# A change to a kernel

A Trainium2 kernel in Tile for eight cores. Each change is traced through the code before it is run; then its result is given, and at the end why.

## The inputs

From the reference program:

~~~python
D_MODEL = 1024
BATCH = 1
SEQ = 1024
DEPTH = 1
N_MIXERS = 2
N_META = 16
CHUNK = 64
FRONT_PAD = CHUNK - N_META
MLSTM_HEADS = 4
MLSTM_DQK = 128
MLSTM_DV = 256
GLA_HEADS = 4
GLA_DK = 128
GLA_DV = 256
GLA_GATE_RANK = 16
GLA_TAU = 16.0
N_GROUPS = 4
EXPERTS_PER_GROUP = 8
N_EXPERTS = N_GROUPS * EXPERTS_PER_GROUP
TOP_K = 2
D_EXPERT = 512
MOE_BLOCK = 128
DEEPNORM_ALPHA = (2.0 * DEPTH) ** 0.25
DEEPNORM_BETA = (8.0 * DEPTH) ** -0.25
LN_EPS = 1e-5
NEG = -1e30
kernel_name = "hybrid_mlstm_gla_hier_moe_deepnorm"
~~~

The reference program's inputs, by name, type and shape, before any split over the cores:

~~~text
x: bfloat16 [1, 1024, 1024]
meta_tokens: bfloat16 [16, 1024]
l0_w_in: bfloat16 [1024, 3080]
l0_b_gates: bfloat16 [8]
l0_head_norm_w: bfloat16 [1024]
l0_w_out: bfloat16 [1024, 1024]
l0_ln1_g: bfloat16 [1024]
l0_ln1_b: bfloat16 [1024]
l0_w_group: bfloat16 [1024, 4]
l0_b_group: bfloat16 [4]
l0_w_router: bfloat16 [1024, 32]
l0_b_router: bfloat16 [32]
l0_w_gate: bfloat16 [32, 1024, 512]
l0_w_up: bfloat16 [32, 1024, 512]
l0_w_down: bfloat16 [32, 512, 1024]
l0_ln2_g: bfloat16 [1024]
l0_ln2_b: bfloat16 [1024]
l1_w_in: bfloat16 [1024, 3088]
l1_w_gate_up: bfloat16 [16, 512]
l1_b_gate: bfloat16 [512]
l1_head_norm_w: bfloat16 [1024]
l1_w_out: bfloat16 [1024, 1024]
l1_ln1_g: bfloat16 [1024]
l1_ln1_b: bfloat16 [1024]
l1_w_group: bfloat16 [1024, 4]
l1_b_group: bfloat16 [4]
l1_w_router: bfloat16 [1024, 32]
l1_b_router: bfloat16 [32]
l1_w_gate: bfloat16 [32, 1024, 512]
l1_w_up: bfloat16 [32, 1024, 512]
l1_w_down: bfloat16 [32, 512, 1024]
l1_ln2_g: bfloat16 [1024]
l1_ln2_b: bfloat16 [1024]
~~~

## The kernel

This version passes the check below.

~~~python
import concourse.bass as bass
import concourse.tile as tile
from concourse import mybir
from concourse.replica_groups import PhysicalAddress, get_dma_mask_from_physical, logical_to_physical_core_id
from concourse.kernels.custom_comms.mesh import (
    tile_mesh_allgather_device,
    tile_mesh_alltoall_device,
    tile_mesh_einops_device,
)
DT = mybir.dt
ALU = mybir.AluOpType
ACTF = mybir.ActivationFunctionType
AX = mybir.AxisListType
BF = DT.bfloat16
F32 = DT.float32
GROUPS = [list(range(8))]
ALPHA = 2.0 ** 0.25
EPS = 1e-5
BIG = 1e30
OOB = 32768
D = 1024
NB = 8
def input_shard_spec():
    return {}
def kernel(tc, ins, outs):
    nc = tc.nc
    out = outs[0]
    pv, psc = nc.vector.partition_id(), nc.scalar.partition_id()
    psy = nc.sync.partition_id()
    V, S, G, PE = nc.vector, nc.scalar, nc.gpsimd, nc.tensor
    def ts(out, in0, s1, op0, s2=None, op1=None, eng=None):
        kw = {} if op1 is None else {"op1": op1}
        return (eng or V).tensor_scalar(out, in0, s1, s2, op0, **kw)
    def stt(out, in0, s, in1, op0, op1, **kw):
        return V.scalar_tensor_tensor(out, in0, s, in1, op0, op1, **kw)
    x = ins["x"][0]
    w_in = ins["l0_w_in"].rearrange("(k p) c -> p k c", p=128)
    from contextlib import ExitStack
    with ExitStack() as st:
        ent = st.enter_context
        ET = mybir.EngineType
        ent(tc.manual_schedule(engines={ET.PE, ET.DVE, ET.Activation}))
        cst = ent(tc.sbuf_pool(name="cst", bufs=1))
        wts = ent(tc.sbuf_pool(name="wts", bufs=1))
        dram = ent(tc.tile_pool(name="dram", bufs=1, space=bass.MemoryType.DRAM))
        ps = ent(tc.psum_pool(name="ps", bufs=1))
        def mm(shape=(128, 512), dt=F32, name="mm"):
            return ps.tile(list(shape), dt, name=name, tag="mm", bufs=5)
        def tp(shape, dt=BF, name="tp"):
            return ps.tile(list(shape), dt, name=name, tag="tp", bufs=2)
        def sm(shape, name="sm"):
            return ps.tile(list(shape), F32, name=name, tag="sm", bufs=1)
        hall = dram.tile([1024, D], BF, name="hall")
        part = [dram.tile([1024, 512], BF, name=f"part{n}") for n in range(2)]
        zb = cst.tile([128, 512], BF, name="zb")
        V.memset(zb[:], 0.0)
        def keep_warm(n, lhsT, rhs):
            pd = mm(name="warm")
            for _ in range(n):
                PE.matmul(pd[:lhsT.shape[-1], :], lhsT=lhsT, rhs=rhs, start=True, stop=True)
        keep_warm(6, zb[:, 0:128], zb[:])
        identf = cst.tile([128, 128], F32, name="identf")
        G.memset(identf[:], 1.0)
        G.affine_select(out=identf[:], in_=identf[:], pattern=[[-1, 128]], compare_op=ALU.is_equal, fill=0.0, base=0, channel_multiplier=1)
        ident = cst.tile([128, 128], BF, name="ident")
        V.tensor_copy(ident[:], identf[:])
        upf = cst.tile([128, 128], F32, name="upf")
        G.memset(upf[:], 1.0)
        G.affine_select(out=upf[:], in_=upf[:], pattern=[[1, 128]], compare_op=ALU.is_ge, fill=0.0, base=0, channel_multiplier=-1)
        upb = cst.tile([128, 128], BF, name="upb")
        V.tensor_copy(upb[:], upf[:])
        mneg = cst.tile([128, 128], F32, name="mneg")
        G.memset(mneg[:], 0.0)
        G.affine_select(out=mneg[:], in_=mneg[:], pattern=[[1, 128]], compare_op=ALU.is_ge, fill=BIG, base=0, channel_multiplier=-1)
        onesf = cst.tile([128, 128], F32, name="onesf")
        G.memset(onesf[:], 1.0)
        onesb = cst.tile([128, 128], BF, name="onesb")
        V.memset(onesb[:], 1.0)
        grp = cst.tile([128, 32], F32, name="grp")
        G.iota(grp[:], pattern=[[1, 4], [0, 8]], base=0, channel_multiplier=0, allow_small_or_imprecise_dtypes=True)
        eid = cst.tile([128, 8, 4], F32, name="eid")
        G.iota(eid[:], pattern=[[1, 8], [8, 4]], base=0, channel_multiplier=0, allow_small_or_imprecise_dtypes=True)
        iota128 = cst.tile([128, 128], BF, name="iota128")
        G.iota(iota128[:], pattern=[[1, 128]], base=1, channel_multiplier=0, allow_small_or_imprecise_dtypes=True)
        infa = cst.tile([128, 8, 4, 5], BF, name="infa")
        infb = cst.tile([128, 8, 4, 5], BF, name="infb")
        for c in range(2):
            G.iota(infa[:, :, :, c], pattern=[[128, 8], [0, 4]], base=-OOB * c, channel_multiplier=0, allow_small_or_imprecise_dtypes=True)
            G.iota(infb[:, :, :, c], pattern=[[0, 8], [0, 4]], base=0, channel_multiplier=1, allow_small_or_imprecise_dtypes=True)
        empty = cst.tile([1, 5], BF, name="empty")
        G.memset(empty[:], 0.0)
        G.memset(empty[:, 1:2], float(OOB))
        steps = cst.tile([128, 7], F32, name="steps")
        G.iota(steps[:], pattern=[[128, 7]], base=128, channel_multiplier=0, allow_small_or_imprecise_dtypes=True)
        nhalf = cst.tile([128, 1], F32, name="nhalf")
        V.memset(nhalf[:], -0.5)
        wg = [wts.tile([128, 8, 512], BF, name=f"wg{g}") for g in range(3)]
        wu = [wts.tile([128, 8, 512], BF, name=f"wu{g}") for g in range(3)]
        wd = [wts.tile([128, 4, 1024], BF, name=f"wd{g}") for g in range(1)]
        wout = wts.tile([128, 8, 1024], BF, name="wout")
        xown = wts.tile([128, 1024], BF, name="xown")
        lnv = wts.tile([128, 4, 1024], BF, name="lnv")
        wr = wts.tile([128, 8, 40], BF, name="wr")
        V.memset(wr[:, :, 4:8], 0.0)
        rb = wts.tile([128, 40], BF, name="rb")
        V.memset(rb[:, 4:8], -BIG)
        gb1 = wts.tile([16, 128], BF, name="gb1")
        queue = []
        def after(bi, name):
            tc.add_manual_dep(getattr(bi, 'ins', bi), name, mybir.DependencyInfo(mybir.DependencyClass.Sync, mybir.DependencyReason.DATA), reason="paced load")
        def bulk(o, i, gate=None):
            bi = nc.sync.dma_start(out=o, in_=i)
            if len(queue) >= 2:
                after(bi, queue[-2])
            if gate is not None:
                after(bi, gate.ins.name)
            queue.append(bi.ins.name)
        def halves(t, src, gate=None):
            n = t.shape[1] // 2
            src = src.rearrange("o (k p) f -> p (o k) f", p=128)
            bulk(t[:, 0:n, :], src[:, 0:n, :], gate)
            bulk(t[:, n:2 * n, :], src[:, n:2 * n, :], gate)
        def load_expert(g, tg, tu, td, gate=None):
            e = bass.ds(psy + 8 * g, 1)
            halves(tg, ins["l0_w_gate"][e], gate)
            halves(tu, ins["l0_w_up"][e])
            if td is not None:
                load_down(g, td)
        def load_down(g, td, gate=None):
            halves(td, ins["l0_w_down"][bass.ds(psy + 8 * g, 1)], gate)
        snd = cst.tile([64, 8, 256], BF, name="snd")
        rcv = cst.tile([64, 8, 256], BF, name="rcv")
        with tc.sbuf_pool(name="mix", bufs=1) as mx:
            wk = mx.tile([128, 8, 128], BF, name="wk")
            wq = mx.tile([128, 8, 128], BF, name="wq")
            wv = mx.tile([128, 8, 264], BF, name="wv")
            wo = mx.tile([128, 8, 256], BF, name="wo")
            xm = mx.tile([16, 1024], BF, name="xm")
            bg = mx.tile([128, 8], BF, name="bg")
            hnw = mx.tile([128, 256], BF, name="hnw")
            pg_ = G.partition_id()
            hc, hcy, hcg = psc // 2, psy // 2, pg_ // 2
            xts = [mx.tile([128, 1024], BF, name="xt", tag=f"xt{j}") for j in range(NB)]
            nc.sync.dma_start(out=wv[:, :, 256:264], in_=w_in[:, :, 3072:3080])
            S.dma_start(out=wv[:, :, 0:256], in_=w_in[:, :, bass.ds(hc * 256 + 1024, 256)])
            S.preload_act_table_set("natural_log_exp_and_others")
            nc.sync.dma_start(out=xts[0][:], in_=x[0:128, :])
            nc.sync.dma_start(out=xm[:], in_=ins["meta_tokens"][:, :])
            for j in range(1, NB):
                nc.sync.dma_start(out=xts[j][:], in_=x[j * 128:(j + 1) * 128, :])
            nc.sync.dma_start(out=wq[:], in_=w_in[:, :, bass.ds(hcy * 128, 128)])
            nc.sync.dma_start(out=wk[:], in_=w_in[:, :, bass.ds(hcy * 128 + 512, 128)])
            nc.sync.dma_start(out=wo[:], in_=w_in[:, :, bass.ds(hcy * 256 + 2048, 256)])
            G.dma_start(out=bg[:], in_=ins["l0_b_gates"][:].partition_broadcast(128))
            G.dma_start(out=hnw[:], in_=ins["l0_head_norm_w"][bass.ds(hcg * 256, 256)].partition_broadcast(128))
            nc.sync.dma_start(out=wr[:, :, 0:4], in_=ins["l0_w_group"].rearrange("(k p) n -> p k n", p=128))
            nc.sync.dma_start(out=wr[:, :, 8:40], in_=ins["l0_w_router"].rearrange("(k p) n -> p k n", p=128))
            G.dma_start(out=rb[:, 0:4], in_=ins["l0_b_group"][:].partition_broadcast(128))
            G.dma_start(out=rb[:, 8:40], in_=ins["l0_b_router"][:].partition_broadcast(128))
            G.dma_start(out=gb1[0:8, :], in_=ins["l0_ln1_g"].rearrange("(k p) -> k p", p=128))
            G.dma_start(out=gb1[8:16, :], in_=ins["l0_ln1_b"].rearrange("(k p) -> k p", p=128))
            bulk(xown[:], x[bass.ds(psy * 128, 128), :])
            wo_d = ins["l0_w_out"].rearrange("(k p) n -> p k n", p=128)
            for q in range(4):
                bulk(wout[:, 2 * q:2 * q + 2, :], wo_d[:, 2 * q:2 * q + 2, :])
            for i, n in enumerate(["l0_ln1_g", "l0_ln1_b"]):
                bulk(lnv[:, i, :], ins[n][:].partition_broadcast(128))
            load_expert(0, wg[0], wu[0], wd[0])
            load_expert(1, wg[1], wu[1], None)
            hnf = mx.tile([128, 256], F32, name="hnf")
            sel3 = mx.tile([27, 9], F32, name="sel3")
            V.tensor_tensor(sel3[:], identf[:27, 0:9], identf[:27, 9:18], ALU.add)
            V.tensor_tensor(sel3[:], sel3[:], identf[:27, 18:27], ALU.add)
            selb = mx.tile([27, 9, 128], BF, name="selb")
            S.copy(selb[:], sel3[:].unsqueeze(2).to_broadcast([27, 9, 128]))
            voff = (pv % 2) * 64
            sel = mx.tile([128, 2, 64], F32, name="sel")
            V.tensor_copy(sel[:], identf[:, bass.ds(voff, 64)].unsqueeze(1).to_broadcast([128, 2, 64]))
            G.tensor_scalar(hnf[:], hnw[:], 0.5, None, ALU.mult)
            xT = mx.tile([128, 8, 1040], BF, name="xT")
            xTm = mx.tile([128, 8, 512], BF, name="xTm")
            voffg = (pg_ % 2) * 64
            vext = mx.tile([128, 9, 257], BF, name="vext")
            V.memset(vext[:, :, 256:257], 1.0)
            gall = mx.tile([128, 9, 8], F32, name="gall")
            V.memset(gall[:, 0, :], 0.0)
            bgf = mx.tile([128, 8], F32, name="bgf")
            def vproj(b):
                n = 16 if b == 0 else 128
                off = 0 if b == 0 else 16 + (b - 1) * 128
                pv_ = mm([128, 264])
                for k in range(8):
                    PE.matmul(pv_[:n, :], lhsT=xT[:, k, off:off + n], rhs=wv[:, k, :], start=(k == 0), stop=(k == 7))
                S.copy(vext[:n, b, 0:256], pv_[:n, 0:256])
                V.tensor_copy(gall[:n, b, :], pv_[:n, 256:264])
            def xtrans(j):
                pt = tp([128, 8, 128])
                for k in range(8):
                    PE.transpose(pt[:, k, :], xts[j][:, k * 128:(k + 1) * 128], ident[:])
                o = 16 + j * 128
                V.tensor_copy(xT[:, 0:4, o:o + 128], pt[:, 0:4, :])
                S.copy(xT[:, 4:8, o:o + 128], pt[:, 4:8, :])
                V.tensor_copy(xTm[:, :, j * 64:(j + 1) * 64], xT[:, :, bass.ds(voff + o, 64)])
            xtrans(0)
            pt = tp([128, 8, 16])
            for k in range(8):
                PE.transpose(pt[:, k, :], xm[:, k * 128:(k + 1) * 128], ident[:16, :16])
            V.tensor_copy(xT[:, :, 0:16], pt[:])
            xtrans(1)
            vproj(0)
            for j in range(1, NB):
                vproj(j)
                if j + 1 < NB:
                    xtrans(j + 1)
            pgt8 = tp([128, 16])
            PE.transpose(pgt8[:], gb1[:], ident[:16, :16])
            gb8 = wts.tile([128, 16], F32, name="gb8")
            S.copy(gb8[:], pgt8[:])
            wrg = wts.tile([128, 8, 40], F32, name="wrg")
            wrb = wts.tile([128, 8, 40], F32, name="wrb")
            G.tensor_tensor(wrg[:], wr[:], gb8[:, 0:8].unsqueeze(2).to_broadcast([128, 8, 40]), ALU.mult)
            G.tensor_tensor(wrb[:], wr[:], gb8[:, 8:16].unsqueeze(2).to_broadcast([128, 8, 40]), ALU.mult)
            wsum = wts.tile([128, 80], F32, name="wsum")
            xh = wts.tile([128, 1024], BF, name="xh")
            xl = wts.tile([128, 1024], BF, name="xl")
            og = mx.tile([128, 4, 256], F32, name="og")
            xs = og[:].rearrange("p a b -> p (a b)")
            G.tensor_scalar(xs, xown[:], ALPHA, None, ALU.mult)
            G.tensor_copy(xh[:], xs)
            G.tensor_tensor(xl[:], xs, xh[:], ALU.subtract)
            vproj(NB)
            vh = pv // 2
            kT = mx.tile([128, 1040], BF, name="kT")
            qT = mx.tile([128, 512], BF, name="qT")
            def kproj(c0, c1):
                pk = mm()
                for k in range(8):
                    PE.matmul(pk[:, 0:c1 - c0], lhsT=wk[:, k, :], rhs=xT[:, k, c0:c1], start=(k == 0), stop=(k == 7))
                S.copy(kT[:, c0:c1], pk[:, 0:c1 - c0])
            V.tensor_copy(bgf[:], bg[:])
            V.tensor_tensor(gall[:], gall[:], bgf[:].unsqueeze(1).to_broadcast([128, 9, 8]), ALU.add)
            li = mx.tile([128, 9], F32, name="li")
            z = mx.tile([128, 9], F32, name="z")
            V.tensor_copy(z[:], gall[:, :, bass.ds(vh + 4, 1)].squeeze(2))
            az = mx.tile([128, 9], F32, name="az")
            stt(az[:], z[:], -1.0, z[:], ALU.mult, ALU.max)
            V.tensor_copy(li[:], gall[:, :, bass.ds(vh, 1)].squeeze(2))
            S.activation(az[:], az[:], ACTF.Exp, scale=-1.0)
            S.activation(az[:], az[:], ACTF.Ln, bias=1.0)
            S.preload_act_table_set("exp_and_others")
            pq = mm()
            for k in range(8):
                PE.matmul(pq[:], lhsT=wq[:, k, :], rhs=xTm[:, k, :], start=(k == 0), stop=(k == 7))
            S.mul(qT[:], pq[:], 128.0 ** -0.5)
            lf = mx.tile([128, 9], F32, name="lf")
            stt(lf[:], z[:], 0.0, az[:], ALU.min, ALU.subtract)
            ts(lf[:, 0:1], lf[:, 0:1], upf[:, 15:16], ALU.mult)
            lpre = mx.tile([128, 9], F32, name="lpre")
            V.tensor_tensor_scan(lpre[:], onesf[:, 0:9], lf[:], 0.0, ALU.mult, ALU.add)
            V.tensor_tensor(lpre[:], lpre[:], lf[:], ALU.subtract)
            pb = sm([128, 9])
            PE.matmul(pb[:], lhsT=upf[:], rhs=lf[:], start=True, stop=False)
            PE.matmul(pb[:], lhsT=onesf[:], rhs=lpre[:], start=False, stop=True)
            a = mx.tile([128, 9], F32, name="a")
            bcum = mx.tile([128, 9], F32, name="bcum")
            V.tensor_tensor(a[:], li[:], pb[:], ALU.subtract)
            pcs = mx.tile([128, 3, 9], BF, name="pcs")
            rem = mx.tile([128, 9], F32, name="rem")
            V.tensor_copy(pcs[:, 0, :], a[:])
            V.tensor_tensor(rem[:], a[:], pcs[:, 0, :], ALU.subtract)
            V.tensor_copy(pcs[:, 1, :], rem[:])
            V.tensor_tensor(pcs[:, 2, :], rem[:], pcs[:, 1, :], ALU.subtract)
            V.tensor_copy(bcum[:], pb[:])
            V.tensor_reduce(wsum[:, 0:40], wrg[:].rearrange("p k n -> p n k"), AX.X, ALU.add)
            V.tensor_reduce(wsum[:, 40:80], wrb[:].rearrange("p k n -> p n k"), AX.X, ALU.add)
            kproj(0, 512)
            pa27 = tp([27, 128])
            PE.transpose(pa27[:], pcs[:].rearrange("p a b -> p (a b)"), ident[:])
            a27 = mx.tile([27, 128], BF, name="a27")
            V.tensor_copy(a27[:], pa27[:])
            md = mx.tile([128, 8, 64], F32, name="md")
            G.tensor_tensor(md[:], a[:, 1:9].unsqueeze(2).to_broadcast([128, 8, 64]), mneg[:, bass.ds(voffg, 64)].unsqueeze(1).to_broadcast([128, 8, 64]), ALU.subtract)
            kproj(1024, 1040)
            pms = sm([128, 16])
            PE.matmul(pms[:], lhsT=selb[:, 0, :], rhs=a27[:, 0:16], start=True, stop=True)
            M = mx.tile([128, 1040], F32, name="M")
            V.tensor_tensor_scan(M[:, 0:16], zb[:, 0:16], pms[:], 0.0, ALU.add, ALU.max)
            for c in range(2):
                pa = mm()
                for i in range(4):
                    PE.matmul(pa[:, i * 128:(i + 1) * 128], lhsT=selb[:, 1 + 4 * c + i, :], rhs=a27[:], start=True, stop=True)
                V.tensor_tensor_scan(M[:, 16 + 512 * c:528 + 512 * c], zb[:], pa[:], M[:, 15 + 512 * c:16 + 512 * c], ALU.add, ALU.max)
            kproj(512, 1024)
            Mm = mx.tile([128, 8, 64], F32, name="Mm")
            Mf = Mm[:].rearrange("p j t -> p (j t)")
            V.tensor_copy(Mm[:], M[:, 16:1040].rearrange("p (j t) -> p j t", t=128)[:, :, bass.ds(voff, 64)])
            V.tensor_tensor(md[:], md[:], Mm[:], ALU.subtract)
            E = mx.tile([128, 8 * 576], BF, name="E")
            Em = mx.tile([16, 512], BF, name="Em")
            W = mx.tile([128, 8, 512], BF, name="W")
            Wm = mx.tile([16, 512], BF, name="Wm")
            for j in range(1, 8, 2):
                G.memset(W[:, j, 64 * (j - 1):64 * j], 0.0)
            def ecols(j):
                S.activation(E[:, j * 512 + (j + 1) * 64:(j + 1) * 512], Mf[:, (j + 1) * 64:512], ACTF.Exp, bias=a[:, j + 1:j + 2], scale=-1.0)
            def scores(j):
                psx = mm()
                PE.matmul(psx[:, 64 * j:512], lhsT=kT[:, 16 + j * 128:16 + (j + 1) * 128], rhs=qT[:, 64 * j:512], start=True, stop=True)
                V.tensor_tensor(W[:, j, 64 * j:512], psx[:, 64 * j:512], E[:, j * 512 + 64 * j:(j + 1) * 512], ALU.mult)
            def numerator(i):
                pn = tp([128, 257], F32, name="pn")
                q0 = i * 128
                for j in range(2 * i + 2):
                    PE.matmul(pn[:], lhsT=W[:, j, q0:q0 + 128], rhs=vext[:, j + 1, :], start=(j == 0), stop=False)
                PE.matmul(pn[:], lhsT=Wm[:, q0:q0 + 128], rhs=vext[:16, 0, :], start=False, stop=True)
                return pn
            def head_norm(i, pn):
                dn = mx.tile([128, 1], F32, name="dn", bufs=4)
                rs = mx.tile([128, 1], F32, name="rs", bufs=4)
                bs = mx.tile([128, 6], F32, name="bs", bufs=4)
                mv = mx.tile([128, 2], F32, name="mv", bufs=4)
                ts(dn[:], pn[:, 256:257], -1.0, ALU.mult, emn[:, i:i + 1], ALU.max)
                V.bn_stats(bs[:], pn[:, 0:256])
                V.tensor_tensor(dn[:], dn[:], pn[:, 256:257], ALU.max)
                V.bn_aggr(mv[:], bs[:])
                ts(rs[:], dn[:], dn[:], ALU.mult, EPS, ALU.mult)
                V.tensor_tensor(rs[:], rs[:], mv[:, 1:2], ALU.add)
                G.tensor_tensor(rs[:], rs[:], nhalf[:], ALU.pow)
                hn = mx.tile([128, 256], F32, name="hn", bufs=4)
                stt(hn[:], pn[:, 0:256], mv[:, 0:1], og[:, i, :], ALU.subtract, ALU.mult)
                for hf in range(2):
                    sl = slice(64 * hf, 64 * hf + 64)
                    if i == 3 and hf == 0:
                        ts(snd[:, 2 * i + hf, :], hn[sl, :], rs[sl, :], ALU.mult)
                    else:
                        S.activation(snd[:, 2 * i + hf, :], hn[sl, :], ACTF.Copy, scale=rs[sl, :])
            ecols(0)
            S.activation(E[:].rearrange("p (j q) -> p j q", q=576)[:, :, 0:64], md[:], ACTF.Exp)
            ecols(1)
            S.activation(Em[:], Mf[:16, :], ACTF.Exp, bias=a[:16, 0:1], scale=-1.0)
            for j in range(2, 7):
                ecols(j)
            def oproj(h):
                po = mm()
                for i in range(2):
                    for k in range(8):
                        PE.matmul(po[:, 256 * i:256 * i + 256], lhsT=xTm[:, k, (2 * h + i) * 128:(2 * h + i + 1) * 128], rhs=wo[:, k, :], start=(k == 0), stop=(k == 7))
                S.activation(og[:, 2 * h:2 * h + 2, :].rearrange("p a b -> p (a b)"), po[:], ACTF.Tanh, scale=0.5)
                ov = og[:, 2 * h:2 * h + 2, :]
                S.activation(ov, ov, ACTF.Copy, bias=1.0)
                G.tensor_tensor(ov, ov, hnf[:].unsqueeze(1).to_broadcast([128, 2, 256]), ALU.mult)
            scores(0)
            scores(1)
            psx = mm()
            PE.matmul(psx[:16, :], lhsT=kT[:, 0:16], rhs=qT[:], start=True, stop=True)
            V.tensor_tensor(Wm[:], psx[:16, :], Em[:], ALU.mult)
            pm = sm([128, 92])
            PE.matmul(pm[:, 0:8], lhsT=sel[:].rearrange("p a b -> p (a b)"), rhs=bcum[:, 1:9], start=True, stop=True)
            for i in range(4):
                PE.matmul(pm[:, 8 + i:9 + i], lhsT=Mf[0:1, i * 128:(i + 1) * 128], rhs=onesf[0:1, 0:1], start=True, stop=True)
            PE.matmul(pm[:, 12:92], lhsT=onesf[:], rhs=wsum[:], start=True, stop=True)
            bm = wts.tile([128, 92], F32, name="bm")
            S.copy(bm[:], pm[:])
            c1, c2 = bm[:, 12:52], bm[:, 52:92]
            emn = mx.tile([128, 4], F32, name="emn")
            for hf in range(2):
                sl = slice(64 * hf, 64 * hf + 64)
                G.tensor_tensor(emn[sl, :], bm[sl, 0:8].rearrange("p (i two) -> p i two", two=2)[:, :, hf], bm[sl, 8:12], ALU.add)
            G.tensor_tensor(c2, c2, rb[:], ALU.add)
            oproj(0)
            S.activation(emn[:], emn[:], ACTF.Exp, scale=-1.0)
            scores(2)
            scores(3)
            pn = numerator(0)
            for i in range(4):
                for j in range(2 * i + 4, min(2 * i + 6, 8)):
                    scores(j)
                if i == 0:
                    oproj(1)
                pn2 = numerator(i + 1) if i < 3 else None
                head_norm(i, pn)
                pn = pn2
            pys = []
            for n in range(2):
                py = mm()
                for w in (xh, xl):
                    PE.matmul(py[:], lhsT=ident[:], rhs=w[:, n * 512:(n + 1) * 512], start=(w is xh), stop=False)
                pys.append(py)
            keep_warm(10, zb[:, 0:128], zb[:])
        tile_mesh_alltoall_device(tc, rcv[:], snd[:], replica_groups=GROUPS)
        with tc.sbuf_pool(name="moe", bufs=1) as mo:
            wg.append(mo.tile([128, 8, 512], BF, name="wg3"))
            wu.append(mo.tile([128, 8, 512], BF, name="wu3"))
            wd += [mo.tile([128, 4, 1024], BF, name=f"wd{g}") for g in range(1, 4)]
            pt = tp([128, 8, 128])
            for r in range(8):
                for c in range(2):
                    gate = PE.transpose(pt[:, (r // 2) * 2 + c, (r % 2) * 64:(r % 2) * 64 + 64], rcv[:, r, c * 128:(c + 1) * 128], ident[:64, :64])
            load_down(1, wd[1], gate)
            wg2d = ins["l0_w_gate"][bass.ds(psy + 16, 1)].rearrange("o (k p) f -> p (o k) f", p=128)
            bulk(wg[2][:, 0:4, :], wg2d[:, 0:4, :])
            hsT = mo.tile([128, 8, 128], BF, name="hsT")
            V.tensor_copy(hsT[:, 0:4, :], pt[:, 0:4, :])
            S.copy(hsT[:, 4:8, :], pt[:, 4:8, :])
            s1 = mo.tile([128, 1024], F32, name="s1")
            s1T = mo.tile([128, 8, 128], F32, name="s1T")
            bs = mo.tile([128, 2, 6], F32, name="bs1")
            h1b = mo.tile([128, 1024], BF, name="h1b")
            for n in range(2):
                sl = slice(n * 512, (n + 1) * 512)
                for k in range(8):
                    PE.matmul(pys[n][:], lhsT=hsT[:, k, :], rhs=wout[:, k, sl], start=False, stop=(k == 7))
                S.copy(s1[:, sl], pys[n][:])
                V.tensor_copy(h1b[:, sl], pys[n][:])
                V.bn_stats(bs[:, n, :], pys[n][:])
            for n in range(2):
                ptf = tp([128, 4, 128], F32)
                for k in range(4):
                    PE.transpose(ptf[:, k, :], s1[:, (n * 4 + k) * 128:(n * 4 + k + 1) * 128], identf[:])
                S.copy(s1T[:, n * 4:n * 4 + 4, :], ptf[:])
            tile_mesh_allgather_device(tc, hall[:, :], h1b[:], "R p f -> S (R p) f", replica_groups=GROUPS)
            def moments(stats):
                mv = mo.tile([128, 2], F32, name="lmv", bufs=2)
                V.bn_aggr(mv[:], stats[:].rearrange("p a b -> p (a b)"))
                rs = mo.tile([128, 1], F32, name="lrs", bufs=2)
                ts(rs[:], mv[:, 1:2], EPS, ALU.add)
                G.tensor_tensor(rs[:], rs[:], nhalf[:], ALU.pow)
                return mv, rs
            mv, rs = moments(bs)
            wpk = mo.tile([128, 8, 6], F32, name="wpk")
            G.tensor_copy(wpk[:, :, 4], mv[:, 0:1].to_broadcast([128, 8]))
            G.tensor_copy(wpk[:, :, 5], rs[:].to_broadcast([128, 8]))
            pl = sm([128, 40])
            for k in range(8):
                gate = PE.matmul(pl[:], lhsT=s1T[:, k, :], rhs=wrg[:, k, :], start=(k == 0), stop=(k == 7))
            keep_warm(18, zb[:, 0:128], zb[:])
            bulk(wg[2][:, 4:6, :], wg2d[:, 4:6, :], gate)
            nmu = mo.tile([128, 1], F32, name="nmu")
            ts(nmu[:], mv[:, 0:1], -1.0, ALU.mult)
            lg = mo.tile([128, 40], F32, name="lg")
            stt(lg[:], c1, nmu[:], pl[:], ALU.mult, ALU.add)
            stt(lg[:], lg[:], rs[:], c2, ALU.mult, ALU.add)
            gm = mo.tile([128, 8], F32, name="gm")
            gi = mo.tile([128, 8], DT.uint32, name="gi")
            V.max(gm[:], lg[:, 0:8])
            V.max_index(gi[:], gm[:], lg[:, 0:8])
            ngm = mo.tile([128, 1], F32, name="ngm")
            ts(ngm[:], gm[:, 0:1], -1.0, ALU.mult)
            ge = mo.tile([128, 4], F32, name="ge")
            pg = mo.tile([128, 1], F32, name="pg")
            S.activation(ge[:], lg[:, 0:4], ACTF.Exp, bias=ngm[:], accum_out=pg[:])
            gif = mo.tile([128, 1], F32, name="gif")
            V.tensor_copy(gif[:], gi[:, 0:1])
            el = mo.tile([128, 32], F32, name="el")
            ts(el[:], grp[:], gif[:], ALU.not_equal, -BIG, ALU.mult)
            V.tensor_tensor(el[:], el[:], lg[:, 8:40], ALU.add)
            v8 = mo.tile([128, 8], F32, name="v8")
            i8 = mo.tile([128, 8], DT.uint32, name="i8")
            V.max(v8[:], el[:])
            dv = mo.tile([128, 1], F32, name="dv")
            V.tensor_tensor(dv[:], v8[:, 1:2], v8[:, 0:1], ALU.subtract)
            S.activation(dv[:], dv[:], ACTF.Exp)
            warm = mo.tile([128, 1], F32, name="warm")
            S.activation(warm[:], dv[:], ACTF.Silu)
            V.max_index(i8[:], v8[:], el[:])
            i8f = mo.tile([128, 2], F32, name="i8f")
            V.tensor_copy(i8f[:], i8[:, 0:2])
            w12 = mo.tile([128, 2], F32, name="w12")
            stt(w12[:, 0:1], dv[:], 1.0, pg[:], ALU.add, ALU.mult)
            V.reciprocal(w12[:, 0:1], w12[:, 0:1])
            V.tensor_tensor(w12[:, 1:2], w12[:, 0:1], dv[:], ALU.mult)
            w8 = mo.tile([128, 2, 8, 4], F32, name="w8")
            for q in range(2):
                ts(w8[:, q, :, :], eid[:], i8f[:, q:q + 1], ALU.is_equal, w12[:, q:q + 1], ALU.mult)
            V.tensor_tensor(wpk[:, :, 0:4], w8[:, 0, :, :], w8[:, 1, :, :], ALU.add)
            wc = mo.tile([128, 8, 6], F32, name="wc")
            tile_mesh_alltoall_device(tc, wc[:], wpk[:], replica_groups=GROUPS)
            mk = mo.tile([128, 8, 4], BF, name="mk")
            gate = ts(mk[:], wc[:, :, 0:4], 0.0, ALU.is_gt)
            wu2d = ins["l0_w_up"][bass.ds(psy + 16, 1)].rearrange("o (k p) f -> p (o k) f", p=128)
            bulk(wg[2][:, 6:8, :], wg2d[:, 6:8, :], gate)
            bulk(wu[2][:, 0:4, :], wu2d[:, 0:4, :])
            pp = sm([128, 8, 4])
            PE.matmul(pp[:].rearrange("p a b -> p (a b)"), lhsT=upb[:], rhs=mk[:].rearrange("p a b -> p (a b)"), start=True, stop=False)
            for r in range(7):
                PE.matmul(pp[:, r + 1:8, :], lhsT=onesb[:], rhs=mk[:, r, :].unsqueeze(1).to_broadcast([128, 7 - r, 4]), start=False, stop=(r == 6))
            pos = mo.tile([128, 8, 4], BF, name="pos")
            V.tensor_tensor(pos[:], pp[:], mk[:], ALU.mult)
            ppf = mo.tile([128, 8, 4], F32, name="ppf")
            V.tensor_copy(ppf[:], pp[:])
            G.tensor_copy(infa[:, :, :, 2], wc[:, :, 0:4])
            G.tensor_tensor(infb[:, :, :, 2], wc[:, :, 0:4], infa[:, :, :, 2], ALU.subtract)
            for c in (3, 4):
                src = wc[:, :, c + 1:c + 2].to_broadcast([128, 8, 4])
                G.tensor_copy(infa[:, :, :, c], src)
                G.tensor_tensor(infb[:, :, :, c], src, infa[:, :, :, c], ALU.subtract)
            keep_warm(4, zb[:, 0:128], zb[:])
            def expert_list(pos):
                ohs = mo.tile([128, 8, 128], BF, name="ohs", bufs=2)
                V.tensor_tensor(ohs[:], iota128[:].unsqueeze(1).to_broadcast([128, 8, 128]), pos.unsqueeze(2).to_broadcast([128, 8, 128]), ALU.is_equal)
                return ohs
            def list_finish(g, ohs, extra=False):
                bufs, sfx = (1, "x") if extra else (4, "")
                gs = slice(g, g + 1) if isinstance(g, int) else g
                pi = sm([128, 5])
                PE.matmul(pi[:], lhsT=onesb[0:1, :], rhs=empty[:], start=True, stop=False)
                for r in range(8):
                    PE.matmul(pi[:], lhsT=ohs[:, r, :], rhs=infa[:, r, gs, :].squeeze(1), start=False, stop=False)
                    PE.matmul(pi[:], lhsT=ohs[:, r, :], rhs=infb[:, r, gs, :].squeeze(1), start=False, stop=(r == 7))
                ii = mo.tile([128, 2], DT.uint32, name="ii" + sfx, bufs=bufs)
                S.copy(ii[:], pi[:, 0:2])
                wt = mo.tile([128, 3], F32, name="wt" + sfx, bufs=bufs)
                S.copy(wt[:], pi[:, 2:5])
                xg = mo.tile([128, 1024], BF, name="xg", bufs=4)
                gi = G.indirect_dma_start(out=xg[:], out_offset=None, in_=hall[:, :], in_offset=bass.IndirectOffsetOnAxis(ap=ii[:, 0:1], axis=0))
                return ii, wt, xg, gi
            def transposed(lst):
                wt, xg = lst[1:3]
                ts(xg[:], xg[:], wt[:, 1:2], ALU.subtract, wt[:, 2:3], ALU.mult)
                xgT = mo.tile([128, 8, 128], BF, name="xgT", bufs=2)
                pts = [tp([128, 4, 128]) for _ in range(2)]
                for k in range(8):
                    PE.transpose(pts[k % 2][:, k // 2, :], xg[:, k * 128:(k + 1) * 128], ident[:])
                for k in range(8):
                    src = pts[k % 2][:, k // 2, :]
                    if k % 2:
                        S.activation(xgT[:, k, :], src, ACTF.Identity, scale=gb8[:, k:k + 1], bias=gb8[:, 8 + k:9 + k])
                    else:
                        ts(xgT[:, k, :], src, gb8[:, k:k + 1], ALU.mult, gb8[:, 8 + k:9 + k], ALU.add)
                return xgT
            def up(w, xgT):
                pdst = mm()
                for f in range(4):
                    for k in range(8):
                        PE.matmul(pdst[:, f * 128:(f + 1) * 128], lhsT=w[:, k, f * 128:(f + 1) * 128], rhs=xgT[:, k, :], start=(k == 0), stop=(k == 7))
                return pdst
            def gate_up(g):
                pgt = up(wg[g], xgTs[g])
                sg = mo.tile([128, 512], F32, name="sg", bufs=2)
                S.activation(sg[:], pgt[:], ACTF.Silu)
                if g < 3:
                    xgTs.append(transposed(lists[g + 1]))
                pup = up(wu[g], xgTs[g])
                hT = mo.tile([128, 512], BF, name="hT", bufs=4)
                V.tensor_tensor(hT[:], sg[:], pup[:], ALU.mult)
                hTs.append(hT)
            def down(n, g, lst=None, hT=None, extra=False):
                ii, wt = (lst or lists[g])[0:2]
                hT = hT or hTs[g]
                pd = mm()
                for f in range(4):
                    PE.matmul(pd[:], lhsT=hT[:, f * 128:(f + 1) * 128], rhs=wd[g][:, f, n * 512:(n + 1) * 512], start=(f == 0), stop=(f == 3))
                ye = h1b[:, n * 512:(n + 1) * 512] if extra else mo.tile([128, 512], BF, name="ye", bufs=6)[:]
                if n and not extra:
                    S.activation(ye, pd[:], ACTF.Copy, scale=wt[:, 0:1])
                else:
                    ts(ye, pd[:], wt[:, 0:1], ALU.mult)
                return n, ii, ye
            def scatter(n, ii, ye):
                sc = G.indirect_dma_start(out=part[n][:, :], out_offset=bass.IndirectOffsetOnAxis(ap=ii[:, 1:2], axis=0), in_=ye, in_offset=None, bounds_check=1023, oob_is_err=False)
                for other in scatters[n]:
                    tc.declare_no_dep(sc.ins, other, reason="disjoint rows")
                scatters[n].append(sc.ins.name)
            scatters = [[], []]
            yr = [mo.tile([128, 8, 512], BF, name=f"yr{n}") for n in range(2)]
            def exchange(last):
                with tc.collective(replica_groups=GROUPS, shared_outs=[yr[0][:], yr[1][:]], sems=2) as cc:
                    inc = []
                    for n in range(2):
                        inc.append(cc.remote_dma_broadcast_einops(yr[n][:], part[n][:, :], remote_sem=cc.sems[n], rearrange="R (S p) f -> S p R f"))
                        for name in scatters[n]:
                            after(cc.last_trigger, name)
                        if n == 0:
                            scatter(*last)
                    for n in range(2):
                        cc.wait_inc(cc.sems[n], inc[n], acquire=[yr[n][:]])
            def overflow():
                blocks = nc.values_load(nblk[127:128, 0:1], min_val=0, max_val=7)
                with tc.If(blocks > 0):
                    pc = sm([128, 8, 4])
                    PE.matmul(pc[:].rearrange("p a b -> p (a b)"), lhsT=onesb[:], rhs=mk[:].rearrange("p a b -> p (a b)"), start=True, stop=True)
                    left = mo.tile([128, 8], F32, name="left")
                    done = mo.tile([128, 4], F32, name="done")
                    V.memset(left[:], -BIG)
                    V.memset(done[:], 128.0)
                    V.tensor_reduce(left[:, 0:4], pc[:].rearrange("p r g -> p g r"), AX.X, ALU.add)
                    ts(left[:, 0:4], left[:, 0:4], 128.0, ALU.subtract)
                    with tc.For_i(0, blocks, 1):
                        m8 = mo.tile([128, 8], F32, name="m8")
                        g8 = mo.tile([128, 8], DT.uint32, name="g8")
                        V.max(m8[:], left[:])
                        V.max_index(g8[:], m8[:], left[:])
                        g = nc.values_load(g8[0:1, 0:1], engines=[ET.SP, ET.PE, ET.DVE], min_val=0, max_val=3)
                        e = bass.ds(psy + 8 * g, 1)
                        nc.sync.dma_start(out=wg[0][:], in_=ins["l0_w_gate"][e].rearrange("o (k p) f -> p (o k) f", p=128))
                        gf = mo.tile([128, 1], F32, name="gf")
                        V.tensor_copy(gf[:], g8[:, 0:1])
                        one = mo.tile([128, 4], F32, name="one")
                        ts(one[:], grp[:].rearrange("p (g e) -> p g e", e=8)[:, :, 0], gf[:], ALU.is_equal, 128.0, ALU.mult)
                        posr = mo.tile([128, 8], BF, name="posr")
                        stt(posr[:], ppf[:, :, bass.ds(g, 1)].squeeze(2), done[:, bass.ds(g, 1)], mk[:, :, bass.ds(g, 1)].squeeze(2), ALU.subtract, ALU.mult)
                        lst = list_finish(bass.ds(g, 1), expert_list(posr[:]), extra=True)
                        for t, name in ((wu[0], "l0_w_up"), (wd[0], "l0_w_down")):
                            after(nc.sync.dma_start(out=t[:], in_=ins[name][e].rearrange("o (k p) f -> p (o k) f", p=128)), lst[3].ins.name)
                        V.tensor_tensor(done[:], done[:], one[:], ALU.add)
                        V.tensor_tensor(left[:, 0:4], left[:, 0:4], one[:], ALU.subtract)
                        xgT = transposed(lst)
                        pgt = up(wg[0], xgT)
                        sg = mo.tile([128, 512], F32, name="sg", bufs=2)
                        S.activation(sg[:], pgt[:], ACTF.Silu)
                        pup = up(wu[0], xgT)
                        hT = mo.tile([128, 512], BF, name="hTx")
                        V.tensor_tensor(hT[:], sg[:], pup[:], ALU.mult)
                        for n in range(2):
                            scatter(*down(n, 0, lst, hT, True))
            lists = []
            for g in range(4):
                lists.append(list_finish(g, expert_list(pos[:, :, g])))
                if g < 3:
                    keep_warm(3, zb[:, 0:128], zb[:])
            over = mo.tile([128, 7, 4], F32, name="over")
            V.tensor_tensor(over[96:128], ppf[96:128, 7, :].unsqueeze(1).to_broadcast([32, 7, 4]), steps[96:128].unsqueeze(2).to_broadcast([32, 7, 4]), ALU.is_gt)
            nbf = mo.tile([128, 1], F32, name="nbf")
            V.tensor_reduce(nbf[96:128], over[96:128].rearrange("p a b -> p (a b)"), AX.X, ALU.add)
            nblk = mo.tile([128, 1], DT.int32, name="nblk")
            V.tensor_copy(nblk[96:128], nbf[96:128])
            gate = lists[1][3]
            def clear(n):
                for q in range(2):
                    bulk(part[n].rearrange("(b p) d -> p b d", p=128)[:, 4 * q:4 * q + 4, :], zb[:].unsqueeze(1).to_broadcast([128, 4, 512]), gate)
            bulk(wu[2][:, 4:8, :], wu2d[:, 4:8, :], gate)
            clear(0)
            clear(1)
            load_expert(3, wg[3], wu[3], None)
            load_down(2, wd[2])
            load_down(3, wd[3])
            for i, n in ((2, "l0_ln2_g"), (3, "l0_ln2_b")):
                bulk(lnv[:, i, :], ins[n][:].partition_broadcast(128))
            hTs, xgTs = [], [transposed(lists[0])]
            gate_up(0)
            gate_up(1)
            scatter(*down(0, 0))
            h1, h1h, h1l = s1, xh, xl
            gate_up(2)
            scatter(*down(0, 1))
            stt(h1[:], s1[:], mv[:, 0:1], lnv[:, 0, :], ALU.subtract, ALU.mult)
            stt(h1[:], h1[:], rs[:], lnv[:, 1, :], ALU.mult, ALU.add)
            scatter(*down(1, 0))
            gate_up(3)
            late = [down(0, 2), down(0, 3), down(1, 1), down(1, 2), down(1, 3)]
            ts(h1h[:], h1[:], ALPHA, ALU.mult)
            stt(h1l[:], h1[:], ALPHA, h1h[:], ALU.mult, ALU.subtract)
            with tc.manual_schedule(engines={ET.Pool}):
                overflow()
                for args in late[:4]:
                    scatter(*args)
                exchange(late[4])
            keep_warm(14, zb[:, 0:128], zb[:])
            s2 = s1
            bs2 = mo.tile([128, 2, 6], F32, name="bs2")
            pys = []
            for n in range(2):
                sl = slice(n * 512, (n + 1) * 512)
                py = mm()
                PE.matmul(py[:], lhsT=ident[:], rhs=h1h[:, sl], start=True, stop=False)
                PE.matmul(py[:], lhsT=ident[:], rhs=h1l[:, sl], start=False, stop=False)
                for r in range(8):
                    PE.matmul(py[:], lhsT=ident[:], rhs=yr[n][:, r, :], start=False, stop=(r == 7))
                V.bn_stats(bs2[:, n, :], py[:])
                pys.append(py)
                if n == 0:
                    keep_warm(6, zb[:, 0:128], zb[:])
            mv, rs = moments(bs2)
            o2 = mo.tile([128, 4, 256], BF, name="o2")
            for n in range(4):
                sl = slice(n * 256, (n + 1) * 256)
                q = (n % 2) * 256
                stt(s2[:, sl], pys[n // 2][:, q:q + 256], mv[:, 0:1], lnv[:, 2, sl], ALU.subtract, ALU.mult)
                stt(o2[:, n, :], s2[:, sl], rs[:], lnv[:, 3, sl], ALU.mult, ALU.add)
            land = wout[:].rearrange("p (n r) (h f) -> p n (r h) f", n=4, h=4)
            with tc.collective(replica_groups=GROUPS, shared_outs=[wout[:]], sems=4) as cc:
                for arm in tc.SwitchCoreId([mybir.EngineType.Pool], n=128):
                    rank = arm.logical % 8
                    dst = logical_to_physical_core_id(arm.logical - rank, arm.node_id_4, trn_type="TRN2")
                    pa = PhysicalAddress.from_phys(dst, node_id=arm.node_id_4)
                    mask = get_dma_mask_from_physical(int(arm) % 128, dst)
                    for n in range(4):
                        cc.remote_dma(land[:, n, rank, :], o2[:, n, :], remote_sem=cc.sems[n], dma_engine_mask=mask, pid=pa.pnc, routing_id=pa.rid)
                    if rank == 0:
                        total = sum(get_dma_mask_from_physical(logical_to_physical_core_id(arm.logical + r, arm.node_id_4, trn_type="TRN2"), dst).bit_count() for r in range(8))
                        for n in range(4):
                            cc.wait_inc(cc.sems[n], total, acquire=[land[:, n, :, :]])
            for n in range(4):
                nc.sync.dma_start(out=out[0].rearrange("(r p) d -> p r d", p=128)[:, :, n * 256:(n + 1) * 256], in_=land[:, n, :, :])
~~~

## The check

Each version is built for the chip and then run in the instruction-level simulator with its race detector on. The run must end, and the outputs must be finite and agree with the reference within bounds. A version can fail by a data race, a semaphore race, a deadlock, NaN or inf, wrong values, a read of memory that it has not written, or a refusal by the build. The simulator fills memory that was never written with NaN and refuses most reads of bytes that still belong to an earlier tile. Tile gives a tile its slot at its first write; tiles of one tag take their slots in the order in which the code first writes them, while other ready work may be reordered; a deadlock over slots is found when the kernel is built.

## Change 1, to the kernel above

~~~diff
--- before.py
+++ after.py
@@ -105,15 +105,15 @@
         rb = wts.tile([128, 40], BF, name="rb")
         V.memset(rb[:, 4:8], -BIG)
         gb1 = wts.tile([16, 128], BF, name="gb1")
-        queue = []
+        queue, depth = [], [2]
         def after(bi, name):
             tc.add_manual_dep(getattr(bi, 'ins', bi), name, mybir.DependencyInfo(mybir.DependencyClass.Sync, mybir.DependencyReason.DATA), reason="paced load")
         def bulk(o, i, gate=None):
             bi = nc.sync.dma_start(out=o, in_=i)
-            if len(queue) >= 2:
-                after(bi, queue[-2])
+            if len(queue) >= depth[0]:
+                after(bi, queue[-depth[0]])
             if gate is not None:
-                after(bi, gate.ins.name)
+                after(bi, getattr(gate, "ins", gate).name)
             queue.append(bi.ins.name)
         def halves(t, src, gate=None):
             n = t.shape[1] // 2
@@ -387,7 +387,13 @@
                     PE.matmul(py[:], lhsT=ident[:], rhs=w[:, n * 512:(n + 1) * 512], start=(w is xh), stop=False)
                 pys.append(py)
             keep_warm(10, zb[:, 0:128], zb[:])
-        tile_mesh_alltoall_device(tc, rcv[:], snd[:], replica_groups=GROUPS)
+        def mesh(dst, src, **word):
+            with tc.collective(replica_groups=GROUPS, shared_outs=[dst], sems=1) as cc:
+                inc = cc.remote_dma_broadcast_einops(dst, src, remote_sem=cc.sems[0], **word)
+                sent = cc.last_trigger
+                cc.wait_inc(cc.sems[0], inc, acquire=[dst])
+            return sent
+        sent = mesh(rcv[:], snd[:], rearrange="R P S F -> S P R F")
         with tc.sbuf_pool(name="moe", bufs=1) as mo:
             wg.append(mo.tile([128, 8, 512], BF, name="wg3"))
             wu.append(mo.tile([128, 8, 512], BF, name="wu3"))
@@ -395,10 +401,11 @@
             pt = tp([128, 8, 128])
             for r in range(8):
                 for c in range(2):
-                    gate = PE.transpose(pt[:, (r // 2) * 2 + c, (r % 2) * 64:(r % 2) * 64 + 64], rcv[:, r, c * 128:(c + 1) * 128], ident[:64, :64])
-            load_down(1, wd[1], gate)
+                    PE.transpose(pt[:, (r // 2) * 2 + c, (r % 2) * 64:(r % 2) * 64 + 64], rcv[:, r, c * 128:(c + 1) * 128], ident[:64, :64])
+            load_down(1, wd[1], sent)
             wg2d = ins["l0_w_gate"][bass.ds(psy + 16, 1)].rearrange("o (k p) f -> p (o k) f", p=128)
             bulk(wg[2][:, 0:4, :], wg2d[:, 0:4, :])
+            bulk(wg[2][:, 4:6, :], wg2d[:, 4:6, :])
             hsT = mo.tile([128, 8, 128], BF, name="hsT")
             V.tensor_copy(hsT[:, 0:4, :], pt[:, 0:4, :])
             S.copy(hsT[:, 4:8, :], pt[:, 4:8, :])
@@ -418,7 +425,7 @@
                 for k in range(4):
                     PE.transpose(ptf[:, k, :], s1[:, (n * 4 + k) * 128:(n * 4 + k + 1) * 128], identf[:])
                 S.copy(s1T[:, n * 4:n * 4 + 4, :], ptf[:])
-            tile_mesh_allgather_device(tc, hall[:, :], h1b[:], "R p f -> S (R p) f", replica_groups=GROUPS)
+            mesh(hall[:, :], h1b[:], repeat="R p f -> S (R p) f")
             def moments(stats):
                 mv = mo.tile([128, 2], F32, name="lmv", bufs=2)
                 V.bn_aggr(mv[:], stats[:].rearrange("p a b -> p (a b)"))
@@ -433,8 +440,8 @@
             pl = sm([128, 40])
             for k in range(8):
                 gate = PE.matmul(pl[:], lhsT=s1T[:, k, :], rhs=wrg[:, k, :], start=(k == 0), stop=(k == 7))
-            keep_warm(18, zb[:, 0:128], zb[:])
-            bulk(wg[2][:, 4:6, :], wg2d[:, 4:6, :], gate)
+            keep_warm(24, zb[:, 0:128], zb[:])
+            bulk(wg[2][:, 6:8, :], wg2d[:, 6:8, :], gate)
             nmu = mo.tile([128, 1], F32, name="nmu")
             ts(nmu[:], mv[:, 0:1], -1.0, ALU.mult)
             lg = mo.tile([128, 40], F32, name="lg")
@@ -474,12 +481,12 @@
                 ts(w8[:, q, :, :], eid[:], i8f[:, q:q + 1], ALU.is_equal, w12[:, q:q + 1], ALU.mult)
             V.tensor_tensor(wpk[:, :, 0:4], w8[:, 0, :, :], w8[:, 1, :, :], ALU.add)
             wc = mo.tile([128, 8, 6], F32, name="wc")
-            tile_mesh_alltoall_device(tc, wc[:], wpk[:], replica_groups=GROUPS)
+            mesh(wc[:], wpk[:], rearrange="R P S F -> S P R F")
             mk = mo.tile([128, 8, 4], BF, name="mk")
             gate = ts(mk[:], wc[:, :, 0:4], 0.0, ALU.is_gt)
             wu2d = ins["l0_w_up"][bass.ds(psy + 16, 1)].rearrange("o (k p) f -> p (o k) f", p=128)
-            bulk(wg[2][:, 6:8, :], wg2d[:, 6:8, :], gate)
-            bulk(wu[2][:, 0:4, :], wu2d[:, 0:4, :])
+            bulk(wu[2][:, 0:4, :], wu2d[:, 0:4, :], gate)
+            bulk(wu[2][:, 4:6, :], wu2d[:, 4:6, :])
             pp = sm([128, 8, 4])
             PE.matmul(pp[:].rearrange("p a b -> p (a b)"), lhsT=upb[:], rhs=mk[:].rearrange("p a b -> p (a b)"), start=True, stop=False)
             for r in range(7):
@@ -562,18 +569,19 @@
                     tc.declare_no_dep(sc.ins, other, reason="disjoint rows")
                 scatters[n].append(sc.ins.name)
             scatters = [[], []]
-            yr = [mo.tile([128, 8, 512], BF, name=f"yr{n}") for n in range(2)]
+            cols = [(0, 0, 512), (1, 0, 256), (1, 256, 512)]
+            yr = [mo.tile([128, 8, c1 - c0], BF, name=f"yr{i}") for i, (n, c0, c1) in enumerate(cols)]
             def exchange(last):
-                with tc.collective(replica_groups=GROUPS, shared_outs=[yr[0][:], yr[1][:]], sems=2) as cc:
+                with tc.collective(replica_groups=GROUPS, shared_outs=[t[:] for t in yr], sems=3) as cc:
                     inc = []
-                    for n in range(2):
-                        inc.append(cc.remote_dma_broadcast_einops(yr[n][:], part[n][:, :], remote_sem=cc.sems[n], rearrange="R (S p) f -> S p R f"))
+                    for i, (n, c0, c1) in enumerate(cols):
+                        inc.append(cc.remote_dma_broadcast_einops(yr[i][:], part[n][:, c0:c1], remote_sem=cc.sems[i], rearrange="R (S p) f -> S p R f"))
                         for name in scatters[n]:
                             after(cc.last_trigger, name)
-                        if n == 0:
+                        if i == 0:
                             scatter(*last)
-                    for n in range(2):
-                        cc.wait_inc(cc.sems[n], inc[n], acquire=[yr[n][:]])
+                    for i in range(3):
+                        cc.wait_inc(cc.sems[i], inc[i], acquire=[yr[i][:]])
             def overflow():
                 blocks = nc.values_load(nblk[127:128, 0:1], min_val=0, max_val=7)
                 with tc.If(blocks > 0):
@@ -625,10 +633,11 @@
             nblk = mo.tile([128, 1], DT.int32, name="nblk")
             V.tensor_copy(nblk[96:128], nbf[96:128])
             gate = lists[1][3]
+            depth[0] = 3
             def clear(n):
                 for q in range(2):
                     bulk(part[n].rearrange("(b p) d -> p b d", p=128)[:, 4 * q:4 * q + 4, :], zb[:].unsqueeze(1).to_broadcast([128, 4, 512]), gate)
-            bulk(wu[2][:, 4:8, :], wu2d[:, 4:8, :], gate)
+            bulk(wu[2][:, 6:8, :], wu2d[:, 6:8, :], gate)
             clear(0)
             clear(1)
             load_expert(3, wg[3], wu[3], None)
@@ -636,7 +645,9 @@
             load_down(3, wd[3])
             for i, n in ((2, "l0_ln2_g"), (3, "l0_ln2_b")):
                 bulk(lnv[:, i, :], ins[n][:].partition_broadcast(128))
+            keep_warm(1, zb[:, 0:128], zb[:])
             hTs, xgTs = [], [transposed(lists[0])]
+            keep_warm(2, zb[:, 0:128], zb[:])
             gate_up(0)
             gate_up(1)
             scatter(*down(0, 0))
@@ -657,25 +668,24 @@
                 exchange(late[4])
             keep_warm(14, zb[:, 0:128], zb[:])
             s2 = s1
-            bs2 = mo.tile([128, 2, 6], F32, name="bs2")
+            bs2 = mo.tile([128, 3, 6], F32, name="bs2")
             pys = []
-            for n in range(2):
-                sl = slice(n * 512, (n + 1) * 512)
-                py = mm()
-                PE.matmul(py[:], lhsT=ident[:], rhs=h1h[:, sl], start=True, stop=False)
-                PE.matmul(py[:], lhsT=ident[:], rhs=h1l[:, sl], start=False, stop=False)
+            for i, (n, c0, c1) in enumerate(cols):
+                sl = slice(n * 512 + c0, n * 512 + c1)
+                py = mm()[:, 0:c1 - c0]
+                PE.matmul(py, lhsT=ident[:], rhs=h1h[:, sl], start=True, stop=False)
+                PE.matmul(py, lhsT=ident[:], rhs=h1l[:, sl], start=False, stop=False)
                 for r in range(8):
-                    PE.matmul(py[:], lhsT=ident[:], rhs=yr[n][:, r, :], start=False, stop=(r == 7))
-                V.bn_stats(bs2[:, n, :], py[:])
-                pys.append(py)
-                if n == 0:
+                    PE.matmul(py, lhsT=ident[:], rhs=yr[i][:, r, :], start=False, stop=(r == 7))
+                V.bn_stats(bs2[:, i, :], py)
+                pys += [py[:, c:c + 256] for c in range(0, c1 - c0, 256)]
+                if i == 0:
                     keep_warm(6, zb[:, 0:128], zb[:])
             mv, rs = moments(bs2)
             o2 = mo.tile([128, 4, 256], BF, name="o2")
             for n in range(4):
                 sl = slice(n * 256, (n + 1) * 256)
-                q = (n % 2) * 256
-                stt(s2[:, sl], pys[n // 2][:, q:q + 256], mv[:, 0:1], lnv[:, 2, sl], ALU.subtract, ALU.mult)
+                stt(s2[:, sl], pys[n], mv[:, 0:1], lnv[:, 2, sl], ALU.subtract, ALU.mult)
                 stt(o2[:, n, :], s2[:, sl], rs[:], lnv[:, 3, sl], ALU.mult, ALU.add)
             land = wout[:].rearrange("p (n r) (h f) -> p n (r h) f", n=4, h=4)
             with tc.collective(replica_groups=GROUPS, shared_outs=[wout[:]], sems=4) as cc:
@@ -690,5 +700,6 @@
                         total = sum(get_dma_mask_from_physical(logical_to_physical_core_id(arm.logical + r, arm.node_id_4, trn_type="TRN2"), dst).bit_count() for r in range(8))
                         for n in range(4):
                             cc.wait_inc(cc.sems[n], total, acquire=[land[:, n, :, :]])
-            for n in range(4):
-                nc.sync.dma_start(out=out[0].rearrange("(r p) d -> p r d", p=128)[:, :, n * 256:(n + 1) * 256], in_=land[:, n, :, :])
+            with tc.If(nc.partition_id() == 0):
+                for n in range(4):
+                    nc.sync.dma_start(out=out[0].rearrange("(r p) d -> p r d", p=128)[:, :, n * 256:(n + 1) * 256], in_=land[:, n, :, :])
~~~

### Trace

1. The diff by hunk.
 - `queue, depth = [], [2]`: `bulk` waits on `queue[-depth[0]]`, and a gate may be a bare instruction.
 - `mesh`: one collective with one semaphore, replacing three helper calls (`snd`→`rcv`, `h1b`→`hall`, `wpk`→`wc`).
 - The first gate is now `sent`, the send trigger, in place of the last transpose.
 - Loads of `wg[2]` move earlier, and `wu[2]` is cut into 0:4, 4:6, 6:8.
 - `keep_warm` goes from 18 to 24, and two new calls (1 and 2) use tag `mm`.
 - `yr` becomes three tiles of widths 512, 256, 256, with three semaphores.
 - `depth[0] = 3` before the late loads.
 - `bs2` becomes `[128, 3, 6]`, and `pys` holds four 256-column views.
 - The output DMAs go under `tc.If(nc.partition_id() == 0)`.

2. Pacing. With depth 2 the third `bulk` waits on `queue[-2]`, the first, as before. At `depth[0] = 3` the queue is already long, so `queue[-3]` exists for `bulk(wu[2][:, 6:8, :]...)`. Does any buffer rely on the tighter pace for safety? The destinations are `part`, `wg[3]`, `wu[3]`, `wd[2]`, `wd[3]` and `lnv`. Their readers are tracked by Tile through the tiles written. The clears write `part[n]` and the scatters write it later; `declare_no_dep` is called only with names from `scatters[n]`, so clear→scatter stays ordered. Pacing only sets traffic.

3. Gate form. `sent = cc.last_trigger` is taken after the send and before `wait_inc`. The passing `after(cc.last_trigger, name)` goes through `getattr(bi, 'ins', bi)`, so it may be either form, and `getattr(gate, "ins", gate).name` handles both. `lists[1][3]` and the PE gates have `.ins`. `ts` returns what `tensor_scalar` returns, as the old `gate = ts(mk...)` used.

4. Could `sent` close a cycle? SP waits for the Pool trigger. The trigger needs `snd` complete and the peers ready to receive into `rcv`. `snd` is written by ACT and DVE in `head_norm`, from loads issued earlier on SP, ACT and Pool; the `wo`, `wq` and `wk` DMAs stand before every `bulk`. `rcv` is in `cst` and has no earlier user. No peer's readiness depends on the gated `wd[1]` load. The old gate, a transpose reading `rcv`, also needed this core's own send to be issued, and the peers' sends besides, so the new wait adds no instruction to wait for.

5. Does the earlier `wd[1]` load land on live `mix` bytes? `wd[1]` is a tile of pool `mo`, opened after `mx` closes, and its first write is that DMA. Tile gives the slot at that write and makes it depend on the release of whatever overlaps. The gate was not the guard for those bytes. `wg[2]` is in `wts` and has had no earlier use.

6. Weight coverage. `wg[2]`: 0:4, 4:6 after the first exchange, 6:8 after the router matmul gives all 8 k slices. `wu[2]`: 0:4 and 4:6 after `mk`, 6:8 after `lists[1][3]` gives all 8. The first readers, `up(wg[2], ...)` and `up(wu[2], ...)` in `gate_up(2)`, come after all of them in code. `wu2d` is defined before all three uses. No slice is left as NaN.

7. `mesh` patterns. `snd` is `[64, 8, 256]` with P=64, S=8, F=256; `"R P S F -> S P R F"` gives on each S a `[64, R=8, 256]` tile, the shape of `rcv`. `wpk` `[128, 8, 6]` → `wc` `[128, 8, 6]` follows the same form. This matches the form in `exchange`, `"R (S p) f -> S p R f"`. For `hall`, `"R p f -> S (R p) f"` puts rank R's 128 rows at 128R, 1024 rows in all, and it is the very string the old allgather call had. Its keyword `repeat=` is handled in library code that is not printed. The transposes read `rcv[:, r, c*128:...]` with r as source rank, which the pattern supplies.

8. `mesh` semaphores. One `cc.sems[0]` per collective, one broadcast, and one `wait_inc` of the returned `inc` with `acquire=[dst]`. No second stream increments that semaphore inside the collective. That is the passing `exchange` with one piece. The allocation across successive collectives lies inside `tc.collective`. Readers of `rcv`, `hall` and `wc` depend on the acquire. The source `h1b` is rewritten only by `down(..., extra=True)` in `overflow`, an access through the tile that the send also reads; the send takes `src` as an operand, so the pair is visible to Tile. `snd` and `wpk` are not rewritten.

9. PSUM slots. `mm` has 5, `tp` 2, `sm` 1, which makes 8 banks. Around the router, `pys` holds two `mm` slots until its copies and `bn_stats`; `keep_warm(24)` takes one tile for all 24 matmuls, with no reader. The new `keep_warm(1)` and `(2)` take one `mm` tile each, before `gate_up(0)` when no `mm` tile is waiting on them. Each writes with `start=True` and rewrites the whole output, which nothing reads. At the tail the order is warm(14), py0, warm(6), py1, py2: five tiles. Three stay live to the final `stt`, and nothing after asks for `mm`. No slot cycle.

10. The exchange by trips.
 - i=0: n=0, `part[0][:, 0:512]`→`yr[0]`, trigger after `scatters[0]`; then `scatter(*last)` with `late[4] = down(1, 3)`, so n=1.
 - i=1: `part[1][:, 0:256]`→`yr[1]` `[128, 8, 256]`; `scatters[1]` now includes the last scatter.
 - i=2: `part[1][:, 256:512]`→`yr[2]`, with the same names.

 Could the third send leave early? `after(cc.last_trigger, name)` runs in its own trip, following its own broadcast call. Row grouping `(S p)` is over 1024 = 8·128 rows and is untouched by the column slice. Runs are 256 bf16 = 512 bytes, which the Trainium skill gives as the DMA line-rate minimum. Three semaphores, three waits, each on its own `inc[i]`.

11. The final sum. `py = mm()[:, 0:c1 - c0]` starts at its bank's base: 512 fp32 fills a 2 KiB bank, 256 fills half. `start=True` on the `h1h` matmul opens each group and `stop` comes at r=7; by the Trainium skill's PSUM page a group's first matmul clears its own bank × quadrant, and each `py` has its own bank. `sl` is 0:512, 512:768, 768:1024, matching widths of `yr[i][:, r, :]`. `keep_warm(6)` sits between py0 and py1 in another slot.

12. Unequal statistics pieces. `bs2` has 512, 256 and 256 elements, and `bn_aggr` reads 18 values. If the aggregation weights pieces equally, mean and variance would be weighted 1/3 each rather than 1/2, 1/4, 1/4. Each record has 6 values for one piece, room for counts beside mean and spread. The Trainium skill does not say what they are. This stays a small open point; a wrong weighting would move the layer-norm statistics slightly, since the pieces are parts of one row.

13. `pys` views: py0 gives columns 0:256 and 256:512, py1 and py2 one each, four in all. `pys[n]` pairs with `sl = n*256`. `stt` reads PSUM `pys[n]` with SBUF `mv` and `lnv`, so only one tensor input is from PSUM.

14. Output guard. Only `rank == 0` waits and acquires `land`, and all cores send to `dst`, the physical id of rank 0. In the old code ranks 1 to 7 wrote `out` from their own `wout`, which held weights, not results; that version passes, so their `out` cannot be what is compared. `partition_id` is per core, and `hc = psc // 2` with eight cores uses it as the rank, so core 0 is the acquiring one. Its four DMAs cover columns 0:1024. The condition form follows `tc.If(blocks > 0)`; whether `nc.partition_id()` without an engine, compared by `==`, yields a condition is builder behaviour not printed. No engine inside the If waits on something a later instruction provides.

15. Weighing. No line found leaves a read unwritten, a wait unmet or a shape off. The riskiest new access is the third send from `part[1]`, closed by `after(cc.last_trigger, name)` over `scatters[1]`, which by then holds the last scatter. Residual doubt lies in unprinted API forms (`repeat=`, `== 0`) and in the unequal `bn_aggr` pieces. The forecast is that the version passes.

Verdict before the run: it passes the check (chance of passing: 77 in 100).

### Result

The version passed the check.

## Why change 1 passed

A near version failed with a data race:

~~~text
concourse.bass_interp.WorkerRaceCondition: Worker process crashed during simulation: 1 (exit code 1), 2 (exit code 1), 4 (exit code 1), 5 (exit code 1), 6 (exit code 1), 7 (exit code 1), 8 (exit code 1)
Worker 1 raised bass_rust.RaceCondition: Multi-core race on part1_115: prior op issued by core 0, current op issued by core 7 (detected on core 0)
READ(part1_115) without proper synchronization with prior op WRITE(part1_115) that updates DMASW4_88 to 48, but this READ only waited on DMASW4_88 >= 32. The prior op is SDMA packet #17 on SWDGE queue 0 (qPoolDynamic) engine 6.
[cut]
~~~

From that version to this one (the hunks that bear on the fault; 10 others are left out):

~~~diff
--- before.py
+++ after.py
@@ -563,16 +570,17 @@
                 scatters[n].append(sc.ins.name)
             scatters = [[], []]
-            yr = [mo.tile([128, 512], BF, name=f"yr{n}") for n in range(2)]
+            cols = [(0, 0, 512), (1, 0, 256), (1, 256, 512)]
+            yr = [mo.tile([128, 8, c1 - c0], BF, name=f"yr{i}") for i, (n, c0, c1) in enumerate(cols)]
             def exchange(last):
-                with tc.collective(replica_groups=GROUPS, shared_outs=[yr[0][:], yr[1][:]], shared_ins=[part[0][:, :], part[1][:, :]], sems=2) as cc:
+                with tc.collective(replica_groups=GROUPS, shared_outs=[t[:] for t in yr], sems=3) as cc:
                     inc = []
-                    for n in range(2):
-                        inc.append(cc.remote_dma_broadcast_einops(yr[n][:], part[n][:, :], remote_sem=cc.sems[n], reduce="R (S p) f -> S p f", op=ALU.add))
+                    for i, (n, c0, c1) in enumerate(cols):
+                        inc.append(cc.remote_dma_broadcast_einops(yr[i][:], part[n][:, c0:c1], remote_sem=cc.sems[i], rearrange="R (S p) f -> S p R f"))
                         for name in scatters[n]:
                             after(cc.last_trigger, name)
-                        if n == 0:
+                        if i == 0:
                             scatter(*last)
-                    for n in range(2):
-                        cc.wait_inc(cc.sems[n], inc[n], acquire=[yr[n][:]], acquire_for_writing=[part[n][:, :]])
+                    for i in range(3):
+                        cc.wait_inc(cc.sems[i], inc[i], acquire=[yr[i][:]])
             def overflow():
                 blocks = nc.values_load(nblk[127:128, 0:1], min_val=0, max_val=7)
~~~

The place most easily broken is `exchange`: `scatter(*last)`, which writes `part[1]` (`late[4] = down(1, 3)`), runs inside the collective, after the first send. What keeps it right is `rearrange="R (S p) f -> S p R f"`, a push: the sender reads its own `part[n]`. In trips i=1 and i=2 `scatters[1]` already holds the last scatter, so `after(cc.last_trigger, name)` puts each send behind every local scatter into `part[1]`, four from `down` calls in order plus any from `overflow`.

The near version had `reduce="R (S p) f -> S p f"`, by the tools' source a read: each receiver pulls from all 8 cores' sources. The same `after` line then orders a core's trigger behind only its own scatters, while core 7 reads core 0's `part1`. The message says just that: prior WRITE issued by core 0, READ by core 7, which "only waited on DMASW4_88 >= 32" where the write "updates DMASW4_88 to 48". The unordered write is likely the scatter issued inside the collective, after `shared_ins=[part[0][:, :], part[1][:, :]]` was stated at its opening; the message does not name the line. The deciding rule, push against pull, comes from the tools' source; the ordering lines come from the code.

On a chip. No chip run of this version is shown, and a pass in the simulator leaves that open.

The trace in hindsight. The forecast was right. Step 10 decided it: it ran the three trips and saw that `scatters[1]` holds the last scatter before both later triggers. It did not state that a push reads only the sender's own `part`, on which the near version turns.

Step 14 is false in "Only `rank == 0` waits": `cc.wait_inc` executes nothing; it declares a count, and later accesses of `land` wait for it. The "three waits" of step 10 are declarations of the same kind: the later reads of each `yr[i]` do the waiting. Step 2's list of destinations loaded at depth 3 leaves out `wu[2]`, whose slice 6:8 is the first of them.

Steps 7 and 14 rested on builder code not printed (`repeat=`, `nc.partition_id() == 0`), and step 12 left the weighting in `bn_aggr` open. The pass shows both forms build and run, and that the 512, 256, 256 pieces agree with the reference within the bounds.

To carry over. When a collective changes between push and pull, ask which core reads the source: a dependency on the local trigger orders a push behind local writes, but not a peer's pull, least of all for a write issued after the collective opens.
